# A change to a kernel

A Trainium2 kernel in Tile. Each change is traced through the code before it is run; then its result is given, and at the end why.

## The inputs

From the reference program:

~~~python
D_MODEL = 1024
BATCH = 1
SEQ = 512
DEPTH = 2
HEAD_DIM = 64
N_MIX_HEADS = D_MODEL // HEAD_DIM
A_Q_HEADS = N_MIX_HEADS // 2
A_KV_HEADS = 2
B_Q_HEADS = N_MIX_HEADS - A_Q_HEADS
B_KV_HEADS = 2
MIX_WIDTH = (A_Q_HEADS + B_Q_HEADS) * HEAD_DIM
QA_W = A_Q_HEADS * HEAD_DIM
KVA_W = A_KV_HEADS * HEAD_DIM
QB_W = B_Q_HEADS * HEAD_DIM
KVB_W = B_KV_HEADS * HEAD_DIM
IN_WIDTH = QA_W + 2 * KVA_W + QB_W + 2 * KVB_W
SPLITS = [QA_W, QA_W + KVA_W, QA_W + 2 * KVA_W, QA_W + 2 * KVA_W + QB_W,
          QA_W + 2 * KVA_W + QB_W + KVB_W]
BLOCK = 128
WINDOW = 128
GRID_W = 64
ROPE_THETA = 10000.0
ROPE_FREQS = HEAD_DIM // 4
PEER_HEADS = 8
PEER_NKEYS = 128
PEER_EXPERTS = PEER_NKEYS * PEER_NKEYS
PEER_DKEY = 256
PEER_TOPK = 16
PEER_CHUNK = 128
DEEPNORM_ALPHA = (2.0 * DEPTH) ** 0.25
DEEPNORM_BETA = (8.0 * DEPTH) ** -0.25
LN_EPS = 1e-5
RMS_EPS = 1e-6
NEG_INF = -1e30
kernel_name = 'hymba_axial_window_peer_encoder'
_drawn_inputs = setup_inputs
def setup_inputs(seed: int = 0) -> dict:
    key = jax.random.key(seed)
    ks = jax.random.split(key, 24)
    L, D = DEPTH, D_MODEL
    beta = DEEPNORM_BETA
    def nrm(k, shape, std):
        return jax.random.normal(k, shape, jnp.float32) * std
    x = nrm(ks[0], (BATCH, SEQ, D), 1.0)
    ln_in_g = 1.0 + nrm(ks[1], (D,), 0.02)
    ln_in_b = nrm(ks[2], (D,), 0.02)
    col_scale = jnp.concatenate([
        jnp.ones((QA_W + KVA_W,), jnp.float32), jnp.full((KVA_W,), beta, jnp.float32),
        jnp.ones((QB_W + KVB_W,), jnp.float32), jnp.full((KVB_W,), beta, jnp.float32)])
    w_in = nrm(ks[3], (L, D, IN_WIDTH), D ** -0.5) * col_scale
    qn_g = 1.0 + nrm(ks[4], (L, HEAD_DIM), 0.02)
    kn_g = 1.0 + nrm(ks[5], (L, HEAD_DIM), 0.02)
    sink = nrm(ks[6], (L, B_Q_HEADS), 0.5)
    gn_a_g = 1.0 + nrm(ks[7], (L, QA_W), 0.02)
    gn_b_g = 1.0 + nrm(ks[8], (L, QB_W), 0.02)
    w_o = nrm(ks[9], (L, MIX_WIDTH, D), beta * MIX_WIDTH ** -0.5)
    ln1_g = 1.0 + nrm(ks[10], (L, D), 0.02)
    ln1_b = nrm(ks[11], (L, D), 0.02)
    peer_wq = nrm(ks[12], (L, D, PEER_HEADS * PEER_DKEY), D ** -0.5)
    peer_keys = nrm(ks[13], (L, PEER_HEADS, 2, PEER_NKEYS, PEER_DKEY // 2), (PEER_DKEY // 2) ** -0.5)
    peer_u = nrm(ks[14], (L, PEER_EXPERTS, D), D ** -0.5)
    peer_v = nrm(ks[15], (L, PEER_EXPERTS, D), beta * (PEER_HEADS * PEER_TOPK) ** -0.5)
    ln2_g = 1.0 + nrm(ks[16], (L, D), 0.02)
    ln2_b = nrm(ks[17], (L, D), 0.02)
    return {'x': x, 'ln_in_g': ln_in_g, 'ln_in_b': ln_in_b, 'w_in': w_in,
            'qn_g': qn_g, 'kn_g': kn_g, 'sink': sink, 'gn_a_g': gn_a_g, 'gn_b_g': gn_b_g,
            'w_o': w_o, 'ln1_g': ln1_g, 'ln1_b': ln1_b, 'peer_wq': peer_wq,
            'peer_keys': peer_keys, 'peer_u': peer_u, 'peer_v': peer_v,
            'ln2_g': ln2_g, 'ln2_b': ln2_b}
def setup_inputs(seed=0):
    import zlib
    import numpy as np
    out = dict(_drawn_inputs(seed))
    spreads = {}
    factors = {'qn_g': 8.0,
     'kn_g': 8.0,
     'sink': 8.0,
     'gn_a_g': 6.721,
     'gn_b_g': 8.0,
     'peer_wq': 2.685,
     'peer_keys': 2.678,
     'peer_u': 2.948,
     'peer_v': 2.681}
    for name, (base, spread) in spreads.items():
        noise = np.random.default_rng([zlib.crc32(name.encode()), seed]).standard_normal(out[name].shape)
        drawn = base * np.exp(spread * noise) if base else spread * noise
        out[name] = __import__('jax').numpy.asarray(drawn.astype(out[name].dtype))
    for name, factor in factors.items():
        out[name] = (out[name] * factor).astype(out[name].dtype)
    return out
~~~

## The kernel

This version passes the check below. Parts that the changes do not touch are left out, as marked.

~~~python
import math
from contextlib import ExitStack
import concourse.bass as bass
import concourse.tile as tile
from concourse import mybir
from concourse._compat import with_exitstack
F32 = mybir.dt.float32
F32R = mybir.dt.float32r
F16 = mybir.dt.float16
BF16 = mybir.dt.bfloat16
I32 = mybir.dt.int32
U32 = mybir.dt.uint32
# ... lines 13 to 15 left out
P = 128
D = 1024
KD = D // P
S = 512
NC = S // P
L = 2
HD = 64
NE = 16384
NB = 128
PH = 8
TK = 16
J = PH * TK
LN_EPS = 1e-5
RMS_EPS = 1e-6
ALPHA = (2.0 * L) ** 0.25
NEG = -1e30
GS = 2.0 ** 15
TG = 32
GB = 4
LEAD = 24
REST = 3
AHEAD = 1
PAD = 8
NTAIL = 6
NCAND = [TK // (a + 1) for a in range(TK)]
COFF = [sum(NCAND[:a]) for a in range(TK)]
NCD = sum(NCAND)
@with_exitstack
def encoder_kernel(ctx: ExitStack, tc: tile.TileContext, x, ln_in_g, ln_in_b, w_in, qn_g, kn_g, sink,
                   gn_a_g, gn_b_g, w_o, ln1_g, ln1_b, peer_wq, peer_keys, peer_ut, peer_u, peer_v,
                   ln2_g, ln2_b, ident_c, cos_c, sin_c, dist_c, iota4_c, look_c, out):
    nc = tc.nc
    v, act, pe, pool = nc.vector, nc.scalar, nc.tensor, nc.gpsimd
    MUL, ADD, SUB, MAX, EQ = ALU.mult, ALU.add, ALU.subtract, ALU.max, ALU.is_equal
# ... lines 50 to 56 stand in the diff
    ws = ctx.enter_context(tc.tile_pool(name="ws", bufs=4))
    dr = ctx.enter_context(tc.tile_pool(name="dr", bufs=1, space=bass.MemoryType.DRAM))
    ps = ctx.enter_context(tc.tile_pool(name="ps", bufs=1, space=bass.MemoryType.PSUM))
    def sbuf(name, bufs=1, side="left"):
        return tc.alloc_tile_pool(name=name, bufs=bufs, side=side, reuse_waits="tile")
    def acc_bank(nm):
        return ps.tile([P, 512], F32, tag="acc", name=nm, bufs=6)
    def mm_bank(nm):
        return ps.tile([P, 512], F32, tag="mm", name=nm, bufs=2)
    def bc(ap, shape):
        return ap.to_broadcast(shape)
    h = cp.tile([P, NC, D], F32, name="h")
    i1f = cp.tile([P, NC, J], F16, name="i1f")
    i2f = cp.tile([P, NC, J], F16, name="i2f")
    gte = cp.tile([P, NC, J], F32, name="gte")
    def rsqrt(src, scale, eps, n, nm):
# ... lines 73 to 75 left out
        v.tensor_scalar(a, src, float(scale), float(eps), op0=MUL, op1=ADD)
        v.tensor_scalar(y.bitcast(I32), a.bitcast(I32), -0.5, 1597463007.0, op0=MUL, op1=ADD)
        for _ in range(3):
            v.scalar_tensor_tensor(t, y, -0.5, y, op0=MUL, op1=MUL)
            v.tensor_tensor(out=t, in0=t, in1=a, op=MUL)
            v.scalar_tensor_tensor(y, t, 1.5, y, op0=ADD, op1=MUL)
        return y
    def bload(src, n, tag):
        t = sm.tile([P, n], F32, tag=tag, name=tag, bufs=1)
        nc.sync.dma_start(t, src[None, :].to_broadcast([P, n]))
# ... lines 86 to 90 left out
    def norm_steps(c, g_t, b_t):
# ... lines 92 to 100 left out
        v.scalar_tensor_tensor(hc, hc, r, b_t, op0=MUL, op1=ADD)
    def layer_norm(c, g_t, b_t):
        for _ in norm_steps(c, g_t, b_t):
            pass
    def transpose_rows(src, dst, nm, lo=None, gain=None, halves=(0, 1)):
        for q in halves:
            qs = slice(q * 4, (q + 1) * 4)
            b = acc_bank(nm)
            for i in range(4):
                k = q * 4 + i
                pe.transpose(b[:, i * P:(i + 1) * P], src[:, k * P:(k + 1) * P], ident)
            bv = b.rearrange("p (k t) -> p k t", k=4)
            if gain is not None:
# ... lines 114 to 116 left out
            if lo is not None:
                v.tensor_tensor(out=lo[:, qs, :], in0=bv, in1=dst[:, qs, :].bitcast(F32), op=SUB)
    def norm_group(cs, g_t, b_t):
        n = len(cs)
        mv = sm.tile([P, NC, 2], F32, tag="ln_mg", name="ln_mg", bufs=1)
        for i, c in enumerate(cs):
# ... lines 123 to 127 left out
        for i, c in enumerate(cs):
            hc = h[:, c, :]
            v.scalar_tensor_tensor(hc, hc, mv[:, i, 0:1], g_t, op0=SUB, op1=MUL)
            v.scalar_tensor_tensor(hc, hc, r[:, i:i + 1], b_t, op0=MUL, op1=ADD)
    def load_w(src, nm):
        t = ws.tile([P, 2048], F32, tag="wst", name=nm)
        nc.sync.dma_start(t, src)
# ... lines 135 to 138 left out
    g_in = bload(ln_in_g, D, "ln_g")
    b_in = bload(ln_in_b, D, "ln_b")
    ident = cp.tile([P, P], F32, name="ident")
    nc.sync.dma_start(ident, ident_c)
# ... lines 143 to 145 left out
    w_first.append(load_w(w_in[0, 1], "w_v"))
    load_x(3)
    def first_norm(c):
        hc = h[:, c, :]
        jk = ws.tile([P, 2048], F32, tag="wst", name="sq")[:, :D]
        s1 = sm.tile([P, 2], F32, tag="fn_s", name="fn_s")
        mean = sm.tile([P, 2], F32, tag="fn_m", name="fn_m")
        act.activation(jk, hc, AF.Copy, accum_out=s1[:, 0:1])
        v.tensor_scalar(mean[:, 0:1], s1[:, 0:1], -1.0 / D, None, op0=MUL)
        v.tensor_scalar(mean[:, 1:2], s1[:, 0:1], 1.0 / D, None, op0=MUL)
        act.activation(jk, hc, AF.Square, bias=mean[:, 0:1], accum_out=s1[:, 1:2])
        r = rsqrt(s1[:, 1:2], 1.0 / D, LN_EPS, 1, "fnr")
        v.scalar_tensor_tensor(hc, hc, mean[:, 1:2], g_in, op0=SUB, op1=MUL)
        v.scalar_tensor_tensor(hc, hc, r, b_in, op0=MUL, op1=ADD)
    layer_norm(0, g_in, b_in)
    iota4 = ws.tile([P, 2048], F32, tag="wst", name="iota4").bitcast(F16)[:, :P * 4]
# ... lines 162 to 167 stand in the diff
    sin = cp.tile([P, NC, HD], F32, name="sin")
    dist = cp.tile([P, 384], BF16, name="dist")
    nc.sync.dma_start(cos.rearrange("p c d -> p (c d)"), cos_c)
    nc.sync.dma_start(sin.rearrange("p c d -> p (c d)"), sin_c)
    nc.sync.dma_start(dist, dist_c)
    for l in range(L):
        xq = sbuf(f"xq{l}", side="right")
# ... lines 175 to 181 left out
        gn = sm.tile([P, KD], F32, tag="gn", name="gn", bufs=1)
# ... lines 183 to 185 left out
        def rotary_tables(g_t):
            for fn, src in (("c", cos), ("s", sin)):
                t = pj.tile([P, NC, HD], F32, tag="tab" + fn, name="tab" + fn, bufs=1)
                pool.tensor_tensor(out=t, in0=src, in1=bc(g_t[:, None, :], [P, NC, HD]), op=MUL)
                tabs[fn] = t
        def norm_keys(kr, ms):
# ... lines 192 to 198 left out
            for c in range(NC):
                xr, tr, dr_ = (t[:, c, 0:2, :].rearrange("p n (a f) -> p (n a) f", a=2) for t in (xn, t2, kr))
                v.tensor_tensor(out=dr_[:, :, :16], in0=xr[:, :, :16], in1=tr[:, :, 16:], op=ADD)
                v.tensor_tensor(out=dr_[:, :, 16:], in0=xr[:, :, 16:], in1=tr[:, :, :16], op=ADD)
        def norm_rope(src, n, c, dst):
# ... lines 204 to 206 left out
            act.activation(sq, src, AF.Square)
            v.tensor_reduce(out=ms, in_=sq, axis=AX.X, op=ADD)
            r = rsqrt(ms, 1.0 / HD, RMS_EPS, n, "nr")
            v.tensor_tensor(out=xn, in0=src, in1=bc(r[:, :, None], [P, n, HD]), op=MUL)
# ... lines 211 to 214 left out
            dr_ = dst.rearrange("p n (a f) -> p (n a) f", a=2)
            v.tensor_tensor(out=dr_[:, :, :16], in0=xr[:, :, :16], in1=tr[:, :, 16:], op=ADD)
            v.tensor_tensor(out=dr_[:, :, 16:], in0=xr[:, :, 16:], in1=tr[:, :, :16], op=ADD)
        vN = ac.tile([P, NC, 256], F32, name="vN")
        khh = ac.tile([P, 4, S], F32R, name="khh")
        kll = ac.tile([P, 4, S], F32R, name="kll")
        qall = ac.tile([P, NC, D], F32, tag="q", name="q")
# ... lines 222 to 228 stand in the diff
            for i in range(2):
                x_ = w[:, i * D:(i + 1) * D]
                hi = pj.tile([P, 4, 256], F32R, tag="whi", name="whi", bufs=4)
                lo = pj.tile([P, 4, 256], F32R, tag="wlo", name="wlo", bufs=4)
                act.copy(hi.rearrange("p k n -> p (k n)"), x_)
                v.tensor_tensor(out=lo.rearrange("p k n -> p (k n)"), in0=x_,
                                in1=hi.rearrange("p k n -> p (k n)").bitcast(F32), op=SUB)
                r.append((hi, lo))
            return r
        def proj(c, w, nm):
            b = acc_bank(nm)
            cs = slice(c * P, (c + 1) * P)
            for k in range(KD):
                hi, lo = w[k // 4]
                pe.matmul(b[:, :256], hTh[:, k, cs], hi[:, k % 4, :], start=k == 0, stop=False)
                pe.matmul(b[:, :256], hTh[:, k, cs], lo[:, k % 4, :], start=False, stop=False)
                pe.matmul(b[:, :256], hTl[:, k, cs], hi[:, k % 4, :], start=False, stop=k == KD - 1)
# ... lines 246 to 250 left out
        for c in gat + dense:
            cs = slice(c * P, (c + 1) * P)
            transpose_rows(h[:, c, :], hTh[:, :, cs], f"tr_h{c}", lo=hTl[:, :, cs])
            if c == gat[0]:
                wk = load_split(w_in[l, 0], "w_k", w_first[0] if l == 0 else None)
            if l == 0 and c != dense[-1]:
                first_norm(c + 1)
            if c == gat[0]:
# ... lines 259 to 263 left out
            v.tensor_reduce(out=kms[:, c, :], in_=sq, axis=AX.X, op=ADD)
# ... lines 265 to 267 left out
        def flip_k(c):
# ... lines 269 to 273 left out
            for src, dst in ((kh, khh), (kl, kll)):
                b = acc_bank("ps_kt")
                for i in range(4):
                    pe.transpose(b[:, i * P:(i + 1) * P], src[:, i].rearrange("p a d -> p (a d)").bitcast(F32), ident)
                act.copy(dst[:, :, c * P:(c + 1) * P], b.rearrange("p (a t) -> p a t", a=4))
        rotary_tables(gq)
        for i in range(4):
            w = load_split(w_in[l, 2 + i], "w_q")
            for c in order:
# ... lines 283 to 287 left out
                else:
                    for j in range(4):
                        o = i * 256 + j * HD
                        act.activation(qall[:, c, o:o + HD], b[:, j * HD:(j + 1) * HD], AF.Copy,
                                       scale=HD ** -0.5 * 2.0 ** ((i - 2) * 4 + j + 1))
                if i == 1:
                    qr = qall[:, c, :].rearrange("p (n d) -> p n d", n=16)
                    norm_rope(qr[:, 0:8, :], 8, c, qr[:, 0:8, :])
# ... lines 296 to 312 left out
        def flip_q(c, part):
            q2 = st[c]["q2"].pop(part)
            b = acc_bank("ps_qt")
            for i in range(4):
                pe.transpose(b[:, i * P:(i + 1) * P], q2[:, i].rearrange("p a d -> p (a d)").bitcast(F32), ident)
# ... lines 318 to 320 left out
        def scores(c, hd):
# ... lines 322 to 327 left out
            b = acc_bank("ps_s")
# ... lines 329 to 332 left out
            if isa:
                nm = sm.tile([P, 1], F32, tag="nm", name="nm", bufs=4)
                v.tensor_reduce(out=nm, in_=b[:, :n], axis=AX.X, op=MAX, negate=True)
                act.activation(pt[:, :n], b[:, :n], AF.Exp, bias=nm, accum_out=den)
            else:
# ... lines 338 to 341 left out
                v.tensor_tensor_reduce(out=sc[:, :n], in0=b[:, :n], in1=dist[:, s0:s0 + n], op0=ADD,
                                       op1=MAX, scale=2.0 ** -(i + 1), scalar=-3e38, accum_out=mx)
                m_ = s_["m8"][:, i:i + 1]
                v.tensor_scalar(m_, mx, sk[:, i:i + 1], -1.0, op0=MAX, op1=MUL)
                act.activation(pt[:, :n], sc[:, :n], AF.Exp, bias=m_, accum_out=den)
            return pt
        def flip(c, hd, pt):
            c0, c1 = span(c, hd)
            n = (c1 - c0) * P
            b = acc_bank("ps_pt")
            for i in range(c1 - c0):
                pe.transpose(b[:, i * P:(i + 1) * P], pt[:, i * P:(i + 1) * P], ident)
# ... lines 354 to 359 left out
        def values(c, hd, pT):
# ... lines 361 to 363 left out
            b = mm_bank("ps_o")
# ... lines 365 to 369 left out
            act.activation(sq, b[:, g * HD:(g + 1) * HD], AF.Square, accum_out=st[c]["ms"][:, hd:hd + 1])
        def finish(c):
# ... lines 372 to 374 left out
            v.tensor_tensor(out=es, in0=sk, in1=s_["m8"], op=ADD)
            act.activation(es, es, AF.Exp)
            v.tensor_tensor(out=den[:, 8:16], in0=den[:, 8:16], in1=es, op=ADD)
# ... lines 378 to 384 left out
        g_1 = bload(ln1_g[l], D, "ln_g")
        b_1 = bload(ln1_b[l], D, "ln_b")
        def mix(c, i, ws_):
            b = acc_bank("ps_m")
            oT = st[c]["oT"]
            for k in range(KD):
                e = k == KD - 1
                if oT[1] is None:
# ... lines 393 to 398 left out
            hs = h[:, c, i * 256:(i + 1) * 256]
            v.scalar_tensor_tensor(hs, hs, ALPHA, b[:, :256], op0=MUL, op1=ADD)
            if oT[1] is not None:
                if i == 0:
                    st[c]["qs"] = at_.tile([P, 4, 6], F32, tag="ln_qs", name="ln_qs", bufs=2)
                v.bn_stats(out=st[c]["qs"][:, i, :], in_=hs)
        def norm_pair(c, half):
# ... lines 406 to 410 left out
            hs = slice(half * 512, (half + 1) * 512)
            hc = h[:, c, hs]
            v.scalar_tensor_tensor(hc, hc, mean, g_1[:, hs], op0=SUB, op1=MUL)
            v.scalar_tensor_tensor(hc, hc, r, b_1[:, hs], op0=MUL, op1=ADD)
        def flip_out(c, half):
            x_ = ao.tile([P, KD, P], F32, tag="oT", name="oT", bufs=1) if half == 0 else st[c]["oTx"]
            st[c]["oTx"] = x_
            if half == 0:
# ... lines 419 to 425 stand in the diff
            transpose_rows(st[c]["o"].rearrange("p n d -> p (n d)"), x_, f"tr_o{c}", gain=gn, halves=(half,))
            hi, lo = st[c]["oT"]
            if lo is not None:
                qs = slice(half * 4, half * 4 + 4)
                act.copy(hi[:, qs, :], x_[:, qs, :])
                v.tensor_tensor(out=lo[:, qs, :], in0=x_[:, qs, :], in1=hi[:, qs, :].bitcast(F32), op=SUB)
        Q = dr.tile([P, PH, 2, P], F32, tag="Q", name=f"Q{l}")
        def sub_keys(cs, xT):
            n = len(cs) * P
            def load(hd):
                ky = kp.tile([P, 2, P], F32, tag="keys", name="keys")
                w = load_w(peer_wq[l, hd], "w_pq").rearrange("p (k n) -> p k n", k=KD)
                nc.sync.dma_start(ky.rearrange("p a n -> p (a n)"), peer_keys[l][:, hd * 256:(hd + 1) * 256])
                return w, ky
            def split(w, p_):
                wp = w[:, :, p_ * P:(p_ + 1) * P]
                if xl is None:
                    return wp, None
                hi = kq.tile([P, KD, P], F32R, tag="wqh", name="wqh")
                act.copy(hi, wp)
                lo = kq.tile([P, KD, P], F32R, tag="wql", name="wql")
                v.tensor_tensor(out=lo, in0=wp, in1=hi.bitcast(F32), op=SUB)
                return hi, lo
            def rank(hd, ky, qq):
                for ci, c in enumerate(cs):
                    b = mm_bank("ps_ps")
                    for p_ in range(2):
                        pe.matmul(b[:, p_ * P:(p_ + 1) * P], qq[p_][:, ci * P:(ci + 1) * P], ky[:, p_, :],
# ... lines 454 to 456 left out
                    if c in gat:
                        nc.sync.dma_start(Q[:, hd], sc)
                    else:
                        for _ in top_keys(tks[c], hd, sc):
                            pass
            pend = None
            xh, xl = xT
# ... lines 464 to 466 left out
            for hd in range(PH):
                w, ky = cur
                qq = []
                for p_ in range(2):
# ... lines 471 to 477 left out
                    b = acc_bank("ps_pq")
                    for k in range(KD):
                        if xl is None:
                            pe.matmul(b[:, :n], hi[:, k, :], xh[:, k, :], start=k == 0, stop=k == KD - 1)
# ... lines 482 to 484 left out
                        pe.matmul(b[:, :n], lo[:, k, :], xh[:, k, :], start=False, stop=k == KD - 1)
                    t = kp.tile([P, 256], F32, tag=f"pq{p_}", name="pq")[:, :n]
                    act.copy(t, b[:, :n])
                    qq.append(t)
                    if p_ == 0 and pend is not None:
# ... lines 490 to 494 left out
        def tk_state(c):
            return dict(sv=tp.tile([P, 2, PH, TK], F32, tag="sv", name="sv", bufs=3),
                        ix=tp.tile([P, 2, PH, TK], U32, tag="ix", name="ix", bufs=3))
        def top16(rows):
            for i in range(2):
                es = slice(i * 8, i * 8 + 8)
# ... lines 501 to 508 left out
        def top_keys(st, hd, sc):
            yield from top16([(st["sv"][:, p_, hd, :], st["ix"][:, p_, hd, :], sc[:, p_, :]) for p_ in range(2)])
        def fold(t, dst):
            for n in (8, 4, 2):
                v.tensor_tensor(out=t[:, :n, :], in0=t[:, :n, :], in1=t[:, n:2 * n, :], op=ADD)
            v.tensor_tensor(out=dst, in0=t[:, 0, :], in1=t[:, 1, :], op=ADD)
        def pair_tiles():
            def small(tag, shape, dt):
                return pt.tile(shape, dt, tag=tag, name=tag, bufs=1)
            return dict(cd=small("cd", [P, PH, NCD], F32), ts=small("ts", [P, PH, TK], F32),
                        pu=small("pu", [P, PH, TK], U32), pos=small("pos", [P, J], F16),
                        xf=small("xf", [P, 2, TK, PH], F16), df=small("df", [P, TK, PH], F16),
                        of=small("of", [P, J], F16),
                        ge=small("ge", [P, TK, J], F16), t1=small("t1", [P, TK, J], F16))
        def pair_steps(st, c, tl):
            sv, ix = st["sv"], st["ix"]
            cd, ts_, pu, pos, xf, df, of, ge, t1 = (tl[k] for k in ("cd", "ts", "pu", "pos", "xf", "df", "of", "ge", "t1"))
            a = 0
            while a < TK:
                a1_ = a
                while a1_ < TK and NCAND[a1_] == NCAND[a]:
# ... lines 530 to 532 left out
                if r == 1:
                    v.tensor_tensor(out=o, in0=bc(sv[:, 0, :, a:a + 1], [P, PH, m]), in1=sv[:, 1, :, :m], op=ADD)
                elif m == 1:
                    v.tensor_tensor(out=o, in0=sv[:, 0, :, a:a1_], in1=bc(sv[:, 1, :, 0:1], [P, PH, r]), op=ADD)
                else:
                    v.tensor_tensor(out=o.rearrange("p h (r m) -> p h r m", m=m),
                                       in0=bc(sv[:, 0, :, a:a1_, None], [P, PH, r, m]),
                                       in1=bc(sv[:, 1, :, None, :m], [P, PH, r, m]), op=ADD)
# ... lines 541 to 545 left out
            for i in range(2):
                v.tensor_copy(xf[:, i].rearrange("p k h -> p h k"), ix[:, i])
            v.tensor_copy(df[:, 0, :], xf[:, 0, 0, :])
            v.tensor_tensor(out=df[:, 1:, :], in0=xf[:, 0, 1:, :], in1=xf[:, 0, :TK - 1, :], op=SUB)
            b8 = [P, TK, J // 8, 8]
# ... lines 551 to 557 left out
            gev = ge.rearrange(e8, e=8)
            t1v = t1.rearrange(e8, e=8)
            gc = gte[:, c, :].rearrange("p (k h) -> p h k", h=PH)
# ... lines 561 to 566 left out
            fold(t1, i1f[:, c, :])
# ... lines 568 to 570 left out
            fold(ge, of)
# ... lines 572 to 577 left out
            fold(t1, i2f[:, c, :])
        def soft(c0, c1):
            n = c1 - c0
            act.activation(gte[:, c0:c1, :], gte[:, c0:c1, :], AF.Exp)
            yield
            gc = gte[:, c0:c1, :].rearrange("p c (k h) -> p c h k", h=PH)
            gs = sm.tile([P, 3, PH], F32, tag="gs", name="gs", bufs=1)[:, :n]
            v.tensor_reduce(out=gs, in_=gc, axis=AX.X, op=ADD)
            v.reciprocal(gs, gs)
            v.tensor_tensor(out=gc, in0=gc, in1=bc(gs[:, :, :, None], [P, n, PH, TK]), op=MUL)
        def top_pairs(c):
            for _ in pair_steps(tks[c], c, pair_tiles()):
                pass
        tks = {}
        xTs = {}
        groups = order[:2], order[2:3], order[3:]
# ... lines 594 to 600 stand in the diff
                    pl, tag = (ac, "q") if g == 1 else (pt, "xT")
                    xTs[g] = pl.tile([P, KD, P], F32, tag=tag, name=f"xT{g}", bufs=1), None
            c = groups[g][ci]
            hi, lo = (t if t is None else t[:, :, ci * P:(ci + 1) * P] for t in xTs[g])
            transpose_rows(h[:, c, :], hi, f"tr_x{c}", lo=lo, halves=(half,))
            if (g, half) == (1, 1):
                hi_, lo_ = (t[:, :, 2 * P:] for t in xTs["d"])
                act.copy(hi_, hi)
                v.tensor_tensor(out=lo_, in0=hi, in1=hi_.bitcast(F32), op=SUB)
        def start(g):
            for c in groups[g]:
                if c in dense:
# ... lines 613 to 615 left out
        def at(i, f, *a):
            later.setdefault(i, []).append((f, a))
        first = []
        def mix2(cs, j):
            w = load_w(w_o[l, j], "w_o").rearrange("p (k n) -> p k n", k=KD)
            ws_ = [(w, None)]
            if len(cs) > 1:
                ws_ = []
                for i in range(2):
# ... lines 625 to 629 left out
                    ws_.append((hi, lo))
            for c in cs:
# ... lines 632 to 639 left out
        for i in range(n + 3):
            for f, a_ in later.pop(i, []):
                f(*a_)
# ... lines 643 to 652 left out
            if 0 <= i - 3 < n:
                c, hd = hs_[i - 3]
                values(c, hd, pTs.pop(i - 3))
                if hd == 15:
# ... lines 657 to 660 left out
                    if c == order[1]:
# ... lines 662 to 669 left out
                        at(i + 16, lambda: first.append(start(0)))
                        for u in range(16, 32):
                            if u % 4:
                                at(i + u, lambda: next(first[0]))
# ... lines 674 to 682 left out
        for _ in one:
            pass
        for _ in range(2):
            next(two)
        for half in range(2):
            flip_out(last, half)
            next(two)
# ... lines 690 to 694 left out
        for _ in range(4):
            next(two)
# ... lines 697 to 699 left out
        next(two)
        top_pairs(order[1])
        for _ in two:
            pass
        ao.release()
        kq.release()
        ac.release()
        gp = sbuf(f"ge{l}")
        xp = sbuf(f"x{l}")
        lp = sbuf(f"lg{l}")
# ... lines 710 to 716 stand in the diff
            c0, c1 = dense[0], dense[-1] + 1
            for _ in soft(c0, c1):
                pass
            i12 = pt.tile([P, 2, 3, P], F32, tag="i12", name="i12", bufs=1)
            b = []
            for i, src in enumerate((i1f, i2f, gte)):
                if i < 2:
                    v.tensor_copy(i12[:, i], src[:, c0:c1, :])
# ... lines 725 to 731 stand in the diff
            v.scalar_tensor_tensor(glf, b[2], GS, gh, op0=MUL, op1=SUB)
            for i in range(2):
                act.copy(iT[:, :, :, i, :], b[i].rearrange("p c (o t) -> p c o t", t=8))
            v.tensor_copy(gl, glf)
            for i, c in enumerate(dense):
                flat[c] = gh[:, i], glf[:, i], gl[:, i], iT[:, i]
        up = sbuf(f"u{l}", bufs=2)
        for tag in ("uh", "ul"):
            up.tile([P, KD, P], F32R, tag=tag, name=tag)
        xTh, xTl = xTs["d"]
        ff = "p k e -> p (k e)"
        gel = []
        def acts():
            for g2 in range(NB // 2):
                ut = load_w(peer_ut[l, g2], "ut")
                for bi in range(2):
                    us = ut[:, bi * D:(bi + 1) * D]
                    b = mm_bank("ps_a")
                    uh = up.tile([P, KD, P], F32R, tag="uh", name="uh")
                    ul = up.tile([P, KD, P], F32R, tag="ul", name="ul")
# ... lines 752 to 761 stand in the diff
        top_pairs(order[2])
        for _ in start(2):
            pass
        STEPS = ND // 8
        am = acts()
        for _ in range(AHEAD):
            next(am)
# ... lines 769 to 772 left out
        sp = sbuf(f"sp{l}", bufs=2, side="right")
        sp.tile([P, 8, P, 2], F16, tag="o12", name="o12")
        for tag in ("ah", "al"):
            sp.tile([P, 4, P, 2], F16, tag=tag, name=tag)
        sp.tile([P, NB, TG], F32, tag="stg", name="stg", bufs=1)
        gg0 = xp.tile([P, NTG, GB, TG], F32, tag="gg", name="gg", bufs=2)
        vts = []
        def load_v(g2):
            vt = ws.tile([P, 2, D], F32, tag="wst", name="vt")
            r0 = l * NE + g2 * 256
            nc.sync.dma_start(vt, peer_v[r0:r0 + 256, :].rearrange("(b p) d -> p b d", p=P))
            vts.append(vt)
        def load_g(t, blk, t0, t1):
            nc.sync.dma_start(t[:, t0:t1].rearrange("p a b t -> p a (b t)"),
                              G[t0:t1, :, blk:blk + GB, :].rearrange("a p b t -> p a (b t)"))
        G = dr.tile([NTG, P, NB, TG], F32, tag="G", name=f"G{l}")
# ... lines 789 to 795 stand in the diff
                        shp = [P, 4, P, 2]
                        def tv(ap):
                            return bc(ap[:, o:o + 8].rearrange("p (q t) -> p q t", t=2)[:, :, None, :], shp)
                        sh2 = [P, 8, P, 2]
                        o12 = sp.tile(sh2, F16, tag="o12", name="o12")
                        o1, o2 = o12[:, 0:4], o12[:, 4:8]
                        iu = iT[:, o // 8].rearrange("p a (q t) -> p (a q) t", t=2)
                        a_h = sp.tile(shp, F16, tag="ah", name="ah")
                        a_l = sp.tile(shp, F16, tag="al", name="al")
                        v.tensor_tensor(out=o12, in0=bc(iota2[:, None, :, :], sh2), in1=bc(iu[:, :, None, :], sh2), op=EQ)
                        v.tensor_tensor(out=a_h, in0=o1, in1=tv(gh), op=MUL)
                        v.tensor_tensor(out=a_l[:, :3], in0=o1[:, :3], op=MUL,
                                        in1=bc(gl[:, o:o + 6].rearrange("p (q t) -> p q t", t=2)[:, :, None, :], [P, 3, P, 2]))
                        for t in range(2):
                            act.activation(a_l[:, 3, :, t], o1[:, 3, :, t], AF.Copy, scale=glf[:, o + 6 + t:o + 7 + t])
                        for q in range(2):
                            b = acc_bank("ps_g")
                            for t in range(4):
                                bs = b[:, t * P:(t + 1) * P]
                                r, e = q * 2 + t // 2, t % 2
                                pe.matmul(bs, o2[:, r, :, e], a_h[:, r, :, e], start=True, stop=False)
                                pe.matmul(bs, o2[:, r, :, e], a_l[:, r, :, e], start=False, stop=True)
# ... lines 818 to 824 stand in the diff
                        keep(0, 2 * GB)
                        keep(2 * GB, NB)
                        continue
                    load_v(0)
                    with tc.manual_schedule(engines={mybir.EngineType.SP}):
                        load_g(gg0, 0, 0, gi)
                        keep(0, 2 * GB)
                        load_g(gg0, 0, gi, NTG)
                        keep(2 * GB, NB)
        for i, _ in enumerate(spread()):
            if (i + 1) * (LEAD - REST - AHEAD) // STEPS > i * (LEAD - REST - AHEAD) // STEPS:
                next(am)
        while len(gel) < LEAD:
            next(am)
        sp.release()
# ... lines 840 to 871 stand in the diff
                for k, shp, dt in (("cd", [PH, NCD], F32), ("ts", [PH, TK], F32), ("pu", [PH, TK], U32), ("pos", [J], F16),
                                   ("xf", [2, TK, PH], F16), ("df", [TK, PH], F16), ("of", [J], F16)):
                    n = math.prod(shp) // (2 if dt == F16 else 1)
                    t = big[2][:, o:o + n]
                    t = t if dt == F32 else t.bitcast(dt)
                    ax = "abc"[:len(shp)]
                    if len(shp) > 1:
                        t = t.rearrange(f"p ({' '.join(ax)}) -> p {' '.join(ax)}", **dict(zip(ax[1:], shp[1:])))
                    tl[k] = t
# ... lines 881 to 908 stand in the diff
            def tail(c=c, acc=acc):
                v.tensor_tensor(out=acc[0], in0=acc[0], in1=acc[1], op=ADD)
                yield
                hc = h[:, c, :]
                v.scalar_tensor_tensor(hc, hc, ALPHA, acc[0], op0=MUL, op1=ADD)
# ... lines 914 to 920 stand in the diff
        b_2 = bload(ln2_b[l], D, "ln_b")
        accb = {}
        for c in dense:
            for n in range(2):
# ... lines 925 to 940 stand in the diff
                    load_v(g2)
                vt = vts[g2]
                if g2 == 0:
                    gg = gg0
                elif (g2 * 2) % GB == 0:
                    gg = xp.tile([P, NTG, GB, TG], F32, tag="gg", name="gg", bufs=2)
                    load_g(gg, g2 * 2, 0, NTG)
                for bi in range(2):
                    blk = g2 * 2 + bi
                    if len(gel) < NB:
                        next(am)
# ... lines 952 to 973 stand in the diff
                            for n in range(2):
# ... lines 975 to 992 stand in the diff
                ns = slice(n * 512, (n + 1) * 512)
                v.scalar_tensor_tensor(hs[n], hs[n], mean, g_2[:, ns], op0=SUB, op1=MUL)
                v.scalar_tensor_tensor(hs[n], hs[n], r, b_2[:, ns], op0=MUL, op1=ADD)
                if l == L - 1:
                    nc.sync.dma_start(out[c * P:(c + 1) * P, ns], hs[n])
        ep.release()
        xq.release()
        up.release()
        lp.release()
        xp.release()
        gp.release()
    for c in gat:
        nc.sync.dma_start(out[c * P:(c + 1) * P, :], h[:, c, :])
def _layout(inputs):
# ... lines 1007 to 1009 left out
    def blocks(w, n):
        return w.reshape(L, KD, P, n, 256).transpose(0, 3, 2, 1, 4).reshape(L, n, P, KD * 256)
    w = a["w_in"]
    qa, ka, va, qb, kb, vb = np.split(w, [512, 640, 768, 1280, 1408], axis=-1)
    w_in = blocks(np.concatenate([ka, kb, va, vb, qa, qb], axis=-1), 6)
    keys = a["peer_keys"].transpose(0, 4, 1, 2, 3).reshape(L, P, PH * 2 * P)
    ut = a["peer_u"].reshape(L, NB // 2, 2, P, KD, P).transpose(0, 1, 5, 2, 4, 3).reshape(L, NB // 2, P, 2 * KD * P)
    pos = np.arange(S)
    rc = np.stack([pos // 64, pos % 64], axis=-1).astype(np.float32)
# ... lines 1019 to 1021 left out
    cos = np.stack([c_, c_], axis=2).reshape(NC, P, HD).transpose(1, 0, 2).reshape(P, NC * HD)
    sin = np.stack([s_, -s_], axis=2).reshape(NC, P, HD).transpose(1, 0, 2).reshape(P, NC * HD)
# ... lines 1024 to 1029 left out
    return [a["x"].reshape(S, D), a["ln_in_g"], a["ln_in_b"], w_in, a["qn_g"], a["kn_g"], a["sink"],
            a["gn_a_g"], a["gn_b_g"], blocks(a["w_o"], 4), a["ln1_g"], a["ln1_b"], blocks(a["peer_wq"], 8), keys,
            ut, a["peer_u"].reshape(L * NE, D), a["peer_v"].reshape(L * NE, D), a["ln2_g"], a["ln2_b"],
# ... lines 1033 to 1035 left out
def kernel(**inputs):
# ... lines 1037 to 1043 left out
    for i, a in enumerate(_layout(inputs)):
# ... lines 1045 to 1047 left out
        args.append(nc.dram_tensor(name, a.shape, _mybir.dt.from_np(a.dtype), kind="ExternalInput").ap())
    args.append(nc.dram_tensor("out_dram", (S, D), F32, kind="ExternalOutput").ap())
# ... lines 1050 to 1052 left out
    return r.results[0]["out_dram"].reshape(1, S, D)
~~~

## The check

Each version is built for the chip and then run in the instruction-level simulator with its race detector on. The run must end, and the outputs must be finite and agree with the reference within bounds. A version can fail by a data race, a semaphore race, a deadlock, NaN or inf, wrong values, a read of memory that it has not written, or a refusal by the build. The simulator fills memory that was never written with NaN and refuses most reads of bytes that still belong to an earlier tile. Tile gives a tile its slot at its first write; tiles of one tag take their slots in the order in which the code first writes them, while other ready work may be reordered; a deadlock over slots is found when the kernel is built. The race detector takes semaphore waits and drains, with what follows from them, as order. Queue order serves between TensorE's matmuls and transposes, except in the row-tile case below; on another engine it does not order a compute instruction's write after an earlier compute instruction's read, whatever the distance. It also counts as data races, when nothing orders them, two engines on one PSUM bank and 32-partition quadrant, reads included; two matmuls from different row tiles of one tiling mode into one bank and quadrant; and two Pool instructions in which different Q7 cores both read or both write the same 16 partitions, the cores being counted from each operand's start partition. A wait on an engine's compute instruction covers its earlier compute instructions. Most reads of SBUF or PSUM bytes last written under another tensor's name are refused, padding included.

## Change 1, to the kernel above

~~~diff
--- before.py
+++ after.py
@@ -50,7 +50,9 @@
     gat = [0]
     dense = [1, 2, 3]
     T0 = dense[0] * P
-    ND = len(dense) * P
+    NF = len(dense) * P
+    ND = NF - TG
+    NQ = P // TG
     NTG = ND // TG
     cp = ctx.enter_context(tc.tile_pool(name="cp", bufs=1))
     sm = ctx.enter_context(tc.tile_pool(name="sm", bufs=2))
@@ -162,6 +164,10 @@
     nc.sync.dma_start(iota4, iota4_c)
     iota2 = cp.tile([P, P, 2], F16, name="iota2")
     v.tensor_copy(iota2, iota4.rearrange("p (n t) -> p n t", t=4)[:, :, 0:2])
+    sel = cp.tile([P, P], F32, name="sel")
+    v.tensor_scalar(sel, ident, 0.0, None, op0=MUL)
+    for q in range(NQ):
+        v.tensor_tensor(out=sel[:, P - TG:], in0=sel[:, P - TG:], in1=ident[:, q * TG:(q + 1) * TG], op=ADD)
     look = cp.tile([P, 3, TK, 8], F16, name="look")
     nc.sync.dma_start(look.rearrange("p a k j -> p (a k j)"), look_c)
     cos = cp.tile([P, NC, HD], F32, name="cos")
@@ -222,7 +228,7 @@
         order = dense + gat
         pj = sbuf(f"pj{l}", bufs=2)
         hTh = pj.tile([P, KD, S], F32R, name="hTh", bufs=1)
-        hTl = xq.tile([P, 2 * KD * ND + PAD], F32R, tag="x", name="hTl")[:, :KD * S].rearrange("p (k t) -> p k t", k=KD)
+        hTl = xq.tile([P, 2 * KD * NF + PAD], F32R, tag="x", name="hTl")[:, :KD * S].rearrange("p (k t) -> p k t", k=KD)
         def load_split(src, nm, w=None):
             w = load_w(src, nm) if w is None else w
             r = []
@@ -419,7 +425,7 @@
                 st[c]["oT"] = x_, None
                 if c in order[:2]:
                     if c == order[0]:
-                        t = xq.tile([P, 2 * KD * ND + PAD], F32R, tag="x", name="oTp")
+                        t = xq.tile([P, 2 * KD * NF + PAD], F32R, tag="x", name="oTp")
                         st["pair"] = t[:, :KD * S].rearrange("p (i k t) -> p i k t", i=2, k=KD)
                     ci = order.index(c)
                     st[c]["oT"] = tuple(st["pair"][:, i, :, ci * P:(ci + 1) * P] for i in range(2))
@@ -594,7 +600,7 @@
         def flip_x(g, ci, half):
             if (ci, half) == (0, 0):
                 if g == 0:
-                    t = xq.tile([P, 2 * KD * ND + PAD], F32R, tag="x", name="xT")[:, :2 * KD * ND].rearrange("p (i k t) -> p i k t", i=2, k=KD)
+                    t = xq.tile([P, 2 * KD * NF + PAD], F32R, tag="x", name="xT")[:, :2 * KD * NF].rearrange("p (i k t) -> p i k t", i=2, k=KD)
                     xTs["d"] = t[:, 0], t[:, 1]
                     xTs[g] = t[:, 0, :, :2 * P], t[:, 1, :, :2 * P]
                 else:
@@ -710,7 +716,7 @@
         flat = {}
         fl = [gp.tile([P, 3, P], F32, tag="ge", name="fl", bufs=LEAD) for _ in range(3)]
         glf = fl[0]
-        gh, gl = (fl[1].rearrange("p c j -> p (c j)").bitcast(F16)[:, i * ND:(i + 1) * ND]
+        gh, gl = (fl[1].rearrange("p c j -> p (c j)").bitcast(F16)[:, i * NF:(i + 1) * NF]
                   .rearrange("p (c j) -> p c j", c=3) for i in range(2))
         iT = fl[2].rearrange("p c j -> p (c j)").bitcast(F16).rearrange("p (c o a t) -> p c o a t", c=3, a=2, t=8)
         def gates():
@@ -725,7 +731,7 @@
                     src = i12[:, i]
                 else:
                     src = src[:, c0:c1, :]
-                b.append(acc_bank("ps_t")[:, :ND].rearrange("p (c j) -> p c j", c=3))
+                b.append(acc_bank("ps_t")[:, :NF].rearrange("p (c j) -> p c j", c=3))
                 for c in range(3):
                     pe.transpose(b[i][:, c, :], src[:, c, :], ident)
             act.activation(gh, b[2], AF.Copy, scale=GS)
@@ -752,10 +758,10 @@
                     act.copy(uh.rearrange(ff), us)
                     v.tensor_tensor(out=ul.rearrange(ff), in0=us, in1=uh.rearrange(ff).bitcast(F32), op=SUB)
                     for k in range(KD):
-                        pe.matmul(b[:, :ND], uh[:, k, :], xTh[:, k, :], start=k == 0, stop=False)
-                        pe.matmul(b[:, :ND], uh[:, k, :], xTl[:, k, :], start=False, stop=False)
-                        pe.matmul(b[:, :ND], ul[:, k, :], xTh[:, k, :], start=False, stop=k == KD - 1)
-                    ge = gp.tile([P, ND], F32, tag="ge", name="ge", bufs=LEAD)
+                        pe.matmul(b[:, :ND], uh[:, k, :], xTh[:, k, :ND], start=k == 0, stop=False)
+                        pe.matmul(b[:, :ND], uh[:, k, :], xTl[:, k, :ND], start=False, stop=False)
+                        pe.matmul(b[:, :ND], ul[:, k, :], xTh[:, k, :ND], start=False, stop=k == KD - 1)
+                    ge = gp.tile([P, NF], F32, tag="ge", name="ge", bufs=LEAD)[:, :ND]
                     act.activation(ge, b[:, :ND], AF.Gelu)
                     gel.append(ge)
                     yield
@@ -789,7 +795,10 @@
         def spread():
             for c in dense:
                 for tg in range(P // TG):
-                    stg = (sp, lp)[tg % 2].tile([P, NB, TG], F32, tag="stg", name="stg", bufs=1)
+                    gi = (c * P + tg * TG - T0) // TG
+                    if gi == NTG:
+                        break
+                    stg = (sp, lp)[(NTG - gi) % 2].tile([P, NB, TG], F32, tag="stg", name="stg", bufs=1)
                     for t8 in range(TG // 8):
                         gh, glf, gl, iT = flat[c]
                         o = tg * TG + t8 * 8
@@ -818,7 +827,6 @@
                             t0 = t8 * 8 + q * 4
                             act.copy(stg[:, :, t0:t0 + 4], b.rearrange("p (t n) -> p n t", t=4))
                         yield
-                    gi = (c * P + tg * TG - T0) // TG
                     def keep(n0, n1):
                         nc.sync.dma_start(G[gi, :, n0:n1, :], stg[:, n0:n1, :])
                     if gi < NTG - 1:
@@ -840,32 +848,80 @@
         ep = sbuf(f"ex{l}", bufs=2, side="right")
         ep.tile([P, D], F32R, tag="vh", name="vh")
         ep.tile([P, D], F32R, tag="vl", name="vl")
-        ep.tile([P, NTG, TG], F32, tag="w", name="w")
-        ep.tile([P, ND], F32R, tag="wh", name="wh")
-        ep.tile([P, ND], F32R, tag="wl", name="wl")
+        ep.tile([P, NF], F32, tag="w", name="w")
+        ep.tile([P, NF], F32R, tag="wh", name="wh")
+        ep.tile([P, NF], F32R, tag="wl", name="wl")
         jobs = []
         slots = lp.tile([P, 4, D], F32, tag="stg", name="gt", bufs=1)
         used = [0]
-        def slot():
+        def slot(s=None):
+            if s is not None:
+                return slots[:, s, :]
             used[0] += 1
             return slots[:, used[0] % 4, :]
-        for c in gat:
+        def gather(src, ix, s=None):
+            t = slot(s)
+            pool.indirect_dma_start(out=t, out_offset=None, in_=src,
+                                    in_offset=bass.IndirectOffsetOnAxis(ap=ix, axis=0))
+            return t
+        def places(c):
             idx = ep.tile([P, J], I32, tag="idx", name="idx", bufs=1)
             fx = ep.tile([P, J], F32, tag="fx", name="fx", bufs=1)
+            return idx, fx
+        def to_rows(c, idx, fx):
+            v.tensor_scalar(fx, i1f[:, c, :], 128.0, float(l * NE), op0=MUL, op1=ADD)
+            v.tensor_tensor(out=idx, in0=fx, in1=i2f[:, c, :], op=ADD)
+        qc = dense[-1]
+        qr = slice(P - TG, P)
+        JQ = J // NQ
+        idx = places(qc)
+        ep.tile([P, J], F32, tag="ga", name="ga", bufs=1)
+        ep.tile([P, J], F32, tag="gw", name="gw", bufs=1)
+        qacc = ep.tile([P, D], F32, tag="gacc0", name="qacc", bufs=1)
+        hq = ep.tile([P, D], F32, tag="gacc1", name="hq", bufs=1)
+        ep.tile([P, 112], BF16, tag="line", name="line", bufs=1)
+        qi = ep.tile([P, JQ], I32, tag="qi", name="qi", bufs=1)
+        qg, qa, qw = (ep.tile([P, JQ], F32, tag=t, name=t, bufs=1) for t in ("qg", "qa", "qw"))
+        to_rows(qc, *idx)
+        for q in range(NQ):
+            rs, js = slice(q * TG, (q + 1) * TG), slice(q * JQ, (q + 1) * JQ)
+            nc.sync.dma_start(qi[rs, :], idx[0][qr, js])
+            nc.sync.dma_start(hq[rs, :], h[qr, qc, :])
+            nc.sync.dma_start(qg[rs, :], gte[qr, qc, js])
+        def qujob(j):
+            t = gather(peer_u, qi[:, j:j + 1])
+            v.tensor_tensor_reduce(out=t, in0=t, in1=hq, op0=MUL, op1=ADD, scale=1.0,
+                                   scalar=0.0, accum_out=qa[:, j:j + 1])
+            if j == JQ - 1:
+                act.activation(qw, qa, AF.Gelu)
+                v.tensor_tensor(out=qw, in0=qw, in1=qg, op=MUL)
+        def qvjob(j, s):
+            t = gather(peer_v, qi[:, j:j + 1], s)
+            if j == 0:
+                v.tensor_scalar(qacc, t, qw[:, j:j + 1], None, op0=MUL)
+            else:
+                v.scalar_tensor_tensor(qacc, t, qw[:, j:j + 1], qacc, op0=MUL, op1=ADD)
+        def qsum(n):
+            ns = slice(n * 512, (n + 1) * 512)
+            b = mm_bank("ps_e")
+            pe.matmul(b, sel, qacc[:, ns], start=True, stop=True)
+            v.scalar_tensor_tensor(h[qr, qc, ns], h[qr, qc, ns], ALPHA, b[qr, :], op0=MUL, op1=ADD)
+        for c in gat:
+            idx, fx = places(c)
             def rank(c=c, idx=idx, fx=fx):
-                sx = slot()
+                sx = ep.tile([P, D], F32, tag="gacc1", name="sx", bufs=1)
                 n = 2 * PH * TK
                 st = {k: t.rearrange("p (a h k) -> p a h k", a=2, h=PH)
                       for k, t in (("sv", sx[:, :n]), ("ix", sx[:, n:2 * n].bitcast(U32)))}
                 sc = []
                 for i in range(2):
-                    t = slot().rearrange("p (h a n) -> p h a n", a=2, n=P)
+                    t = slot(i).rearrange("p (h a n) -> p h a n", a=2, n=P)
                     nc.sync.dma_start(t, Q[:, i * 4:(i + 1) * 4])
                     sc.append(t)
                 yield
                 for hd in range(PH):
                     yield from top_keys(st, hd, sc[hd // 4][:, hd % 4])
-                big = [slot() for _ in range(3)]
+                big = [slot(i) for i in range(3)]
                 tl = dict(ge=big[0].bitcast(F16), t1=big[1].bitcast(F16))
                 tl = {k: t.rearrange("p (a j) -> p a j", a=TK) for k, t in tl.items()}
                 o = 0
@@ -881,28 +937,22 @@
                     o += n
                 yield from pair_steps(st, c, tl)
                 yield from soft(c, c + 1)
-                v.tensor_scalar(fx, i1f[:, c, :], 128.0, float(l * NE), op0=MUL, op1=ADD)
-                v.tensor_tensor(out=idx, in0=fx, in1=i2f[:, c, :], op=ADD)
+                to_rows(c, idx, fx)
             ranks = rank()
             a_ = ep.tile([P, J], F32, tag="ga", name="ga", bufs=1)
             w_ = ep.tile([P, J], F32, tag="gw", name="gw", bufs=1)
-            acc = [ep.tile([P, D], F32, tag=f"gacc{i}", name="gacc", bufs=1) for i in range(2)]
-            ep.tile([P, 112], BF16, tag="line", name="line", bufs=1)
-            def gather(src, j, idx=idx):
-                t = slot()
-                pool.indirect_dma_start(out=t, out_offset=None, in_=src,
-                                        in_offset=bass.IndirectOffsetOnAxis(ap=idx[:, j:j + 1], axis=0))
-                return t
-            def ujob(j, c=c, a_=a_, w_=w_, gather=gather):
-                t = gather(peer_u, j)
+            acc = []
+            def ujob(j, c=c, a_=a_, w_=w_, idx=idx):
+                t = gather(peer_u, idx[:, j:j + 1])
                 v.tensor_tensor_reduce(out=t, in0=t, in1=h[:, c, :], op0=MUL, op1=ADD, scale=1.0,
                                        scalar=0.0, accum_out=a_[:, j:j + 1])
                 if j == J - 1:
                     act.activation(w_, a_, AF.Gelu)
                     v.tensor_tensor(out=w_, in0=w_, in1=gte[:, c, :], op=MUL)
-            def vjob(j, acc=acc, w_=w_, c=c, gather=gather):
-                t = gather(peer_v, j)
+            def vjob(j, acc=acc, w_=w_, c=c, idx=idx):
+                t = gather(peer_v, idx[:, j:j + 1])
                 if j < 2:
+                    acc.append(ep.tile([P, D], F32, tag=f"gacc{j}", name="gacc", bufs=1))
                     v.tensor_scalar(acc[j], t, w_[:, j:j + 1], None, op0=MUL)
                 else:
                     v.scalar_tensor_tensor(acc[j % 2], t, w_[:, j:j + 1], acc[j % 2], op0=MUL, op1=ADD)
@@ -914,7 +964,12 @@
                 yield
                 yield from norm_steps(c, g_2, b_2)
             steps = tail()
-            jobs += [(lambda j, ranks=ranks: next(ranks, None), j) for j in range(37)]
+            jobs += [(qujob, j) for j in range(JQ)]
+            rk = [(lambda j, ranks=ranks: next(ranks, None), j) for j in range(37)]
+            qv = [(lambda j: qvjob(j, 2 + j % 2 if j < 15 else 3), j) for j in range(JQ)]
+            for i in range(37):
+                jobs += rk[i:i + 1] + (qv[i - 1:i] if 1 <= i < 33 else [])
+            jobs += [(qsum, n) for n in range(2)]
             jobs += [(ujob, j) for j in range(J)] + [(vjob, j) for j in range(J)]
             jobs += [(lambda j, steps=steps: next(steps, None), j) for j in range(7)]
         g_2 = bload(ln2_g[l], D, "ln_g")
@@ -925,16 +980,21 @@
                 accb[c, n] = acc_bank(f"ff{c}{n}")
         def combine(c, n, blk, wh, wl, vh, vl):
             ci = dense.index(c)
-            cs = slice(ci * P, (ci + 1) * P)
+            cs = slice(ci * P, min(ci * P + P, ND))
             ns = slice(n * 512, (n + 1) * 512)
-            b = accb[c, n]
+            b = accb[c, n][:cs.stop - cs.start]
             pe.matmul(b, wh[:, cs], vh[:, ns], start=blk == 0, stop=False)
             pe.matmul(b, wh[:, cs], vl[:, ns], start=False, stop=False)
             pe.matmul(b, wl[:, cs], vh[:, ns], start=False, stop=blk == NB - 1)
         gg = None
         parts = []
-        done = 0
-        pace = [0 if b < 1 or b >= NB - 6 else 4 if b < NB - LEAD else 1 for b in range(NB)]
+        done = [0]
+        def more(want):
+            while done[0] < want:
+                f, j = jobs[done[0]]
+                done[0] += 1
+                f(j)
+        pace = [0 if b < 1 or b >= NB - 6 else 5 if b < NB - LEAD else 2 for b in range(NB)]
         with tc.manual_schedule(engines={mybir.EngineType.DVE}):
             for g2 in range(NB // 2):
                 if g2 > 0:
@@ -952,22 +1012,22 @@
                     turn = max(0, blk + LEAD - NB) % 3
                     if turn == 1:
                         t = xTs["d"][blk // 3 % 2].rearrange("p k n -> p (k n)")
-                        vh, vl, wh, wl = t[:, :D], t[:, D:2 * D], t[:, 2 * D:2 * D + ND], t[:, 2 * D + ND:2 * (D + ND)]
+                        vh, vl, wh, wl = t[:, :D], t[:, D:2 * D], t[:, 2 * D:2 * D + ND], t[:, 2 * D + NF:2 * D + NF + ND]
                     else:
                         vp, tg_h, tg_l = (up, "uh", "ul") if turn else (ep, "vh", "vl")
                         vh = vp.tile([P, D], F32R, tag=tg_h, name="vh")
                         vl = vp.tile([P, D], F32R, tag=tg_l, name="vl")
                         wp, tg_h, tg_l, nb = (gp, "ge", "ge", LEAD) if turn else (ep, "wh", "wl", None)
-                        wh = wp.tile([P, ND], F32R, tag=tg_h, name="wh", bufs=nb)
-                        wl = wp.tile([P, ND], F32R, tag=tg_l, name="wl", bufs=nb)
+                        wh = wp.tile([P, NF], F32R, tag=tg_h, name="wh", bufs=nb)[:, :ND]
+                        wl = wp.tile([P, NF], F32R, tag=tg_l, name="wl", bufs=nb)[:, :ND]
                     act.copy(vh, vt[:, bi, :])
                     v.tensor_tensor(out=vl, in0=vt[:, bi, :], in1=vh.bitcast(F32), op=SUB)
                     ge = gel[blk]
-                    w_ = ep.tile([P, NTG, TG], F32, tag="w", name="w")
-                    v.scalar_tensor_tensor(w_, gg[:, :, blk % GB, :], 1.0 / GS,
+                    wf = ep.tile([P, NF], F32, tag="w", name="w")[:, :ND]
+                    v.scalar_tensor_tensor(wf.rearrange("p (a t) -> p a t", a=NTG), gg[:, :, blk % GB, :], 1.0 / GS,
                                            ge.rearrange("p (a t) -> p a t", a=NTG), op0=MUL, op1=MUL)
-                    wf = w_.rearrange("p a t -> p (a t)")
                     act.copy(wh, wf)
+                    more(min(done[0] + 1, len(jobs) * sum(pace[:blk + 1]) // sum(pace)))
                     v.tensor_tensor(out=wl, in0=wf, in1=wh.bitcast(F32), op=SUB)
                     if blk < NB - NTAIL:
                         for c in dense:
@@ -975,18 +1035,15 @@
                                 combine(c, n, blk, wh, wl, vh, vl)
                     else:
                         parts.append((blk, wh, wl, vh, vl))
-                    want = len(jobs) * sum(pace[:blk + 1]) // sum(pace)
-                    while done < want:
-                        f, j = jobs[done]
-                        f(j)
-                        done += 1
+                    more(len(jobs) * sum(pace[:blk + 1]) // sum(pace))
         for c in dense:
             st = sm.tile([P, 2, 6], F32, tag="ln_st", name="ln_st")
             hs = [h[:, c, n * 512:(n + 1) * 512] for n in range(2)]
             for n in range(2):
                 for p_ in parts:
                     combine(c, n, *p_)
-                v.scalar_tensor_tensor(hs[n], hs[n], ALPHA, accb[c, n], op0=MUL, op1=ADD)
+                m = P - TG if c == dense[-1] else P
+                v.scalar_tensor_tensor(hs[n][:m], hs[n][:m], ALPHA, accb[c, n][:m], op0=MUL, op1=ADD)
                 v.bn_stats(out=st[:, n, :], in_=hs[n])
             mean, r = moments(st)
             for n in range(2):
~~~

### Trace

1. Hunks in order.
 - Constants: NF = 384, ND = 352, NQ = 4, NTG = 11.
 - `sel` [P,P] F32 joins `cp`, built from `ident` on DVE.
 - xq tag "x", `gh`/`gl` and "ps_t" move from ND to NF.
 - `acts`: matmuls over 352 columns; "ge" slots keep 384.
 - `spread`: break at gi == NTG, and stg parity by `(NTG - gi) % 2`.
 - ep: NF-wide "w", "wh", "wl"; new qi, qg, qa, qw, qacc, hq; explicit slots; `rank` puts sx in "gacc1".
 - Jobs: qujob, qvjob mixed with rank steps, qsum; acc tiles made lazily.
 - `combine` and the final add take 96 rows for c = 3; `more` also runs before wl.

2. `sel`. `v.tensor_scalar(sel, ident, 0.0, None, op0=MUL)` writes all 128 columns as zeros, since `ident` is finite and was loaded by an earlier DMA. Four adds put ident[:, 32q:32q+32] onto columns 96..127, so sel[p, 96+t] = 1 where p mod 32 = t. By the Trainium skill's TensorE page a matmul gives lhsT.T @ rhs, so row 96+t of `sel.T @ qacc` sums the four partitions t, 32+t, 64+t, 96+t. Both operands are written in full.

3. `spread`. With T0 = 128: c=1, tg=0 gives gi=0 and stg index 11%2 = 1, lp; gi=1 gives sp; c=2, tg=2 gives gi=6 and lp; the last, gi=10, gives lp; c=3, tg=3 gives gi=11 and breaks before any tile is made. The tail `load_g(gg0, 0, 0, gi)` and `load_g(gg0, 0, gi, NTG)` run at gi=10. Yields are 11*4 = 44 = STEPS. Is some of G unwritten? `keep` covers all 128 blocks for gi 0..10, and G has 11 groups. sp's last user is gi=9, ahead of `sp.release()`.

4. xTs["d"] is [P, 8, 384] twice, so the second group's `[:, :, 2*P:]` is still 128 wide and `x[:, k, :ND]` is written. For turn == 1 the flat half has 3072 elements: vh 0..1024, vl ..2048, wh 2048..2400, wl 2432..2784. The name is the same tile's, and its last matmul reader ends when gel is full at blk 103; turn starts at blk 105. "ge" and "wh" tiles are read only over the 352 columns that were written. gg [P,11,4,32], sliced at blk%4, matches ge viewed as 11 x 32.

5. `combine`. c=1 uses columns 0..128; c=3 uses 256..min(384,352) = 352, so 96 rows of its bank. start=True comes at blk 0, and every later matmul covers the same rows. The final stt reads [:96] for c=3. No row 96..127 of accb[3] is read.

6. The moved token quarter. `to_rows(qc, *idx)` writes fx and idx in full from i1f, i2f. The three DMAs per q fill rows 32q..32q+32 of qi, hq, qg from source partitions 96..127 and columns 32q..32q+32; q=0..3 covers all 128 partitions. The gate column order equals the index column order, as ujob pairs idx column j with gte column j. gte was normalised by `soft(c0, c1)` over dense. h at that point is the input to the experts, and the dense adds come only after the loop. qa columns 0..31 are all written before the Gelu at j=31.

7. Slots. qujob rotates all four. Then rk[0] loads sc into slots 0 and 1 by DMA, behind the gathers' readers in Tile's tracking. qv[i-1] follows rk[i] and uses 2 + j%2 for j<15, then 3. Can a gather destroy slot 2 while `big[2]` holds cd? The last slot-2 gather is j=14, at i=15. The first rank step is the DMA; top16 loops `for i in range(2)`, and with a yield per pass the eight heads take steps 1..16, so `big` begins at 17. The yield itself is in a left-out line; later steps use slot 3 only, which fits that count. With one yield per head it would clash, but no printed line shows that. Slots 0 and 1 are never touched by qvjob.

8. Tags with bufs=1. "gacc1": hq (last read by qujob 31), sx (first written by the top16 of rk[1]), acc[1] (vjob 1). "gacc0": qacc (last read by qsum's matmul), acc[0] (vjob 0). First writes follow code order and each earlier tile's readers come before. "idx": the quarter's idx is read by DMAs only; gat's is written at the end of rank. sv and ix live in sx, whose reads end in pair_steps, long before vjob.

9. Deadlock from `more` ahead of wl. DVE is in program order there. The qsum stt waits for PE; could PE hold a matmul waiting for this block's wl? combine(blk) is traced after wl, which is traced after qsum, and an instruction is scheduled only after its dependences are. qsum's "mm" bank needs an older "mm" tile drained: a ps_a tile by Gelu into a ge slot that the write of `wf` in an earlier block frees, or the first qsum's tile by its stt, and both precede it. No cycle. The same placing puts a job between the write of `wf` and wl, and no job writes `wf`, so nothing is overwritten.

10. Operands. `h[qr, qc, ns]` and `b[qr, :]` both start at partition 96; only one input is in PSUM. qsum writes the mm bank with start=True, all 128 rows, and DVE reads after it. No new DVE operation has SBUF inputs in different quadrants, a hang that the Trainium skill's VectorE page describes. Gathers are SWDGE, and slots are in SBUF.

11. Names and ends. `qr` was a view in the projection loop, used there at once; it becomes a slice before qsum and is reassigned in the next layer. `acc` is a list shared by vjob and tail, filled at j=0,1. Jobs number 32+37+32+2+256+7 = 366; pace is zero from blk 122, so all are issued by blk 121. Then bn_stats reads rows 0..95 from accb and 96..127 from qsum's write, each scaled by ALPHA once.

12. Space: `sel` adds 512 B, the four q tiles 512 B, while gg shrinks by 2 x 512 B. In the expert phase, with `ep` open, this evens out; the phases without `xp` gain 512 B, and their total cannot be formed.

13. Weighing: no fault followed to a failure. The riskiest access is the gather into slot 2 beside rank's `big[2]`, closed by `2 + j % 2 if j < 15 else 3` as far as the printed loop shows. The remaining doubts are the left-out yields and 512 B of space. The forecast is that the run ends with matching outputs.

Verdict before the run: it passes the check (chance of passing: 77 in 100).

### Result

The version passed the check.

## Why change 1 passed

A near version produced NaN or inf:

~~~text
NonfiniteError: gt_7067 has 196608 nonfinite elements, 75%
~~~

From that version to this one:

~~~diff
--- before.py
+++ after.py
@@ -967,10 +967,8 @@
             jobs += [(qujob, j) for j in range(JQ)]
             rk = [(lambda j, ranks=ranks: next(ranks, None), j) for j in range(37)]
-            qv = [(lambda j: qvjob(j, 2 + j % 2 if j < 24 else 3), j) for j in range(JQ)]
+            qv = [(lambda j: qvjob(j, 2 + j % 2 if j < 15 else 3), j) for j in range(JQ)]
             for i in range(37):
-                jobs += rk[i:i + 1] + (qv[i - 1:i] if 1 <= i < 25 else [])
-                if i >= 25 and i % 2:
-                    jobs += qv[24 + (i - 25) // 2:25 + (i - 25) // 2]
-            jobs += qv[30:] + [(qsum, n) for n in range(2)]
+                jobs += rk[i:i + 1] + (qv[i - 1:i] if 1 <= i < 33 else [])
+            jobs += [(qsum, n) for n in range(2)]
             jobs += [(ujob, j) for j in range(J)] + [(vjob, j) for j in range(J)]
             jobs += [(lambda j, steps=steps: next(steps, None), j) for j in range(7)]
~~~

It holds because the quarter's value gathers keep off `big[2]` once the rank generator owns it. `big = [slot(i) for i in range(3)]` puts `ge` and `t1` of `pair_steps` in slots 0 and 1 and the small tiles `cd`, `ts`, `pu`, `pos`, `xf`, `df`, `of` in slot 2. `qvjob(j, 2 + j % 2 if j < 15 else 3)` follows `rk[j + 1]`, so slot 2 is last gathered into at j = 14, after `rk[15]`; later `qvjob` gathers use slot 3 alone.

The near version kept `2 + j % 2` up to j < 24, so j = 16, 18, 20 and 22, after `rk[17]` to `rk[23]`, wrote `peer_v` rows over slot 2. The message fits: 196608 is 75% of 262144, which is 128 times the 2048 F16 elements that `wide(pos)` reads, in the tile named `gt`. Likely the positions in `pu` were read as U32 from float32 row bytes, and their copy into the F16 `pos` gave inf. The message does not name the writer. `slots` is one tile, so Tile orders such accesses and data is lost without a race.

The rule is the code's: two live uses may not share a slot. The near version also changed the pacing of `qv` in the loop, but there slot 3 serves every j from 24.

On a chip. No chip run of this version is shown, and a pass in the simulator leaves that open.

The trace in hindsight. Step 7 decided it: it put the last slot-2 gather at "j=14, at i=15" and named `big[2]` as what it could destroy. Its claim that "`big` begins at 17" rests on yields in left-out lines of `top16`. The result and the near run agree with it, though they do not fix the step.

Step 3 is false in "sp's last user is gi=9, ahead of `sp.release()`". That holds only for `stg`; `o12`, `ah` and `al` are also sp tiles and are written at gi = 10. The release still follows the whole loop, so nothing changes. Step 6 is loose in giving all three DMAs the columns 32q..32q+32: the one into `hq` takes every column of `h[qr, qc, :]`, as the dot product with a whole `peer_u` row needs.

The pass also settles step 12's doubt: the added 512 B of `sel` fits.

To carry over. When a new gather job is interleaved with a generator that parks scratch in numbered slots of one tile, tabulate by job number which slot each side holds, and check the last gather into a shared slot against the step that first writes scratch there.
